# A change to a kernel

A Trainium2 kernel in Tile for eight cores. Each change is traced through the code before it is run; then its result is given, and at the end why.

## The inputs

From the reference program:

~~~python
D_MODEL = 1024
BATCH = 1
SEQ = 512
DEPTH = 1
CHUNK = 64
EPS = 1e-6
GMLP_BLOCK = 128
GMLP_GROUPS = 4
GMLP_GROUP_DIM = 128
GMLP_WIDTH = GMLP_GROUPS * GMLP_GROUP_DIM
HG_HEADS = 8
HG_DK = 128
HG_DV = D_MODEL // HG_HEADS
HG_WIDTH = HG_HEADS * HG_DK
HG_VWIDTH = HG_HEADS * HG_DV
N_BRANCH = 2
D_FF = 4 * D_MODEL
IN_SPLITS = (GMLP_WIDTH, GMLP_WIDTH, HG_WIDTH, HG_WIDTH, HG_VWIDTH, HG_VWIDTH, D_MODEL, D_MODEL)
IN_COLS = sum(IN_SPLITS)
DEPTH_2 = 2
N_A = DEPTH_2 // 2
N_B = DEPTH_2 - N_A
N_HEADS = 16
HEAD_DIM = D_MODEL // N_HEADS
CONV_W = 3
D_FF_2 = 2816
Q_BLOCK = 128
_drawn_inputs = setup_float32
def setup_float32(seed=0):
    out = dict(first_inputs(seed))
    for name, value in second_inputs(seed + 1).items():
        if name != "x":
            out[name + "_2"] = value
    return out
def setup_float32(seed=0):
    import zlib
    import numpy as np
    out = dict(_drawn_inputs(seed))
    spreads = {}
    factors = {'gmlp_ln_g': 3.265,
     'gmlp_ln_b': 8.0,
     'gmlp_bs': 2.757,
     'hg_norm_g': 2.942,
     'attn_norm_2': 3.383,
     'ffn_norm_2': 5.384,
     'kv_norm_2': 28.985,
     'k_norm_2': 31.997,
     'q_norm_2': 27.439}
    for name, (base, spread) in spreads.items():
        noise = np.random.default_rng([zlib.crc32(name.encode()), seed]).standard_normal(out[name].shape)
        drawn = base * np.exp(spread * noise) if base else spread * noise
        out[name] = __import__('jax').numpy.asarray(drawn.astype(out[name].dtype))
    for name, factor in factors.items():
        out[name] = (out[name] * factor).astype(out[name].dtype)
    return out
def setup_inputs():
    return {k: jnp.asarray(v).astype(jnp.bfloat16) for k, v in setup_float32(0).items()}
~~~

## The kernel

This version passes the check below. Parts that the changes do not touch are left out, as marked.

~~~python
import concourse.bass as bass
from concourse import mybir
F32 = mybir.dt.float32
F16 = mybir.dt.float16
BF = mybir.dt.bfloat16
ACT = mybir.ActivationFunctionType
OP = mybir.AluOpType
AX = mybir.AxisListType
RG = [list(range(8))]
ALL8 = ("core_a", "core_b", "hbm")
EPS = 1e-6
def input_shard_spec():
    return {
        "gmlp_ln_g": (None, ALL8),
        "gmlp_ln_b": (None, ALL8),
        "gmlp_ws": (None, ("core_a", "core_b"), None, None),
        "gmlp_bs": (None, ("core_a", "core_b"), None),
        "w_up_a": (None, None, ALL8),
        "w_up_b": (None, None, ALL8),
        "w_out": (None, None, ALL8),
        "norm_ffn": (None, ALL8),
        "w_ff1": (None, None, ALL8),
# ... lines 23 to 33 left out
SEGS = ((0, 256), (256, 256))
def kernel(tc, ins, outs):
    from contextlib import ExitStack
    with ExitStack() as es:
        Kern(tc, ins, outs[0], es).build()
def weave(lag, a, b):
    for _ in range(lag):
        next(a, None)
    live = [a, b]
# ... lines 43 to 49 left out
    def __init__(self, i, t0, W, prev):
        self.i, self.t0, self.W, self.prev = i, t0, W, prev
        self.NT, self.NC = W // 128, W // 32
        self.tiles = range(t0 // 128, (t0 + W) // 128)
class Kern:
    def __init__(self, tc, ins, out, es):
        self.tc, self.nc, self.ins, self.out, self.es = tc, tc.nc, ins, out, es
        self.uid = 0
        op = lambda n, **k: es.enter_context(tc.tile_pool(name=n, bufs=1, **k))
        self.cp, self.wp, self.agp, self.rot = op("const"), op("weights"), op("ag"), op("rot")
        self.pp = op("ps", space=bass.MemoryType.PSUM)
    def id(self):
        self.uid += 1
        return self.uid
    def a(self, s, shape, dt, name):
        return self.ap_.tile(shape, dt, name="%s_%d" % (name, s.i))
    def r2(self, s, shape, dt, tag):
        return self.ap_.tile(shape, dt, name="%s_%d" % (tag, self.id()), tag=tag, bufs=len(SEGS))
    def xt(self, s):
        return self.rot.tile([128, s.W], F32, name="xres_%d" % self.id(), tag="xres", bufs=5)
    def r(self, shape, dt, tag="t"):
        n = 1
        for d in shape[1:]:
            n *= d
        by = n * mybir.dt.size(dt)
        cls, bufs = ("w2k", 8) if by > 1024 else ("w1k", 24) if by > 512 else ("w5h", 8) if by > 64 else ("tiny", 24)
        return self.rot.tile(shape, dt, name="%s_%d" % (tag, self.id()), tag=cls, bufs=bufs)
    def ps(self, shape, dt=F32):
        return self.pp.tile(list(shape), dt, name="ps_%d" % self.id(), tag="ps", bufs=7)
    def warm(self, n):
        for _ in range(n):
            self.mm(self.wps[:], self.idb[:], self.wrow[:], True, True)
    def mm(self, out, lhsT, rhs, start, stop):
        return self.nc.tensor.matmul(out, lhsT, rhs, start=start, stop=stop)
    def kmm(self, out, wfn, rfn, n):
        for j in range(n):
            self.mm(out, wfn(j), rfn(j), j == 0, j == n - 1)
    def act(self, out, in_, f, **kw):
        return self.nc.scalar.activation(out, in_, f, **kw)
    def tt(self, out, a, b, op, eng=None):
        return (eng or self.nc.vector).tensor_tensor(out, a, b, op)
    def stt(self, out, in0, s, in1, op0, op1):
        return self.nc.vector.scalar_tensor_tensor(out, in0, s, in1, op0, op1)
    def ts(self, out, in0, s1, op0, s2=None, op1=OP.bypass, eng=None):
        return (eng or self.nc.vector).tensor_scalar(out, in0, s1, s2, op0, op1)
    def agt(self, shape, dt, tag):
        pool = self.ap_ if tag in ("fin", "agm") else self.agp
        return pool.tile(shape, dt, name="%s_%d" % (tag, self.id()), tag=tag, bufs={"ag": 5, "fin": 4, "agm": 1}.get(tag, 2))
    def gather(self, s, srcs, stream):
        outs = [self.agt([src.shape[0], 8] + list(src.shape[1:]), dt, tag) for src, dt, tag in srcs]
        with self.tc.collective(replica_groups=RG, shared_outs=[o[:] for o in outs], sems=len(srcs), stream="%s%d" % (stream, s.i)) as cc:
            incs = [cc.remote_dma_broadcast_einops(o[:], src, remote_sem=sem, repeat="R p f -> S p R f")
                    for o, (src, _, _), sem in zip(outs, srcs, cc.sems)]
            for o, inc, sem in zip(outs, incs, cc.sems):
                cc.wait_inc(sem, inc, acquire=[o[:]])
        return outs
    def a2a(self, s, src, F, dt, tag):
        o = self.agt([128, 8, F], dt, tag)
        with self.tc.collective(replica_groups=RG, shared_outs=[o[:]], sems=1, stream="m%d" % s.i) as cc:
            (recv,) = cc.sems
            inc = cc.remote_dma_broadcast_einops(o[:], src, remote_sem=recv, rearrange="R p S f -> S p R f")
            cc.wait_inc(recv, inc, acquire=[o[:]])
        return o
    def later(self, src, shape, name, parts=None):
        t = self.wp.tile(shape, BF, name=name)
        for dst, sr in (parts(t) if parts else [(t[:], src)]):
            self.pending.append((t, dst, sr))
        return t
    def pump(self, n=1):
        for t, dst, src in self.pending[:n]:
            self.nc.vector.memset(dst[0:1, 0:1] if len(dst.shape) == 2 else dst[0:1, 0:1, 0:1], 0.0)
            self.nc.sync.dma_start(dst, src, allow_slow_non_contiguous=dst.shape[-1] < 16)
        del self.pending[:n]
    def table(self, name):
        self.nc.scalar.preload_act_table_set(name)
    def load(self, src, shape, name, pool=None):
        t = (pool or self.wp).tile(shape, BF, name=name)
        self.nc.sync.dma_start(t[:], src)
        return t
    def consts(self):
        nc, cp = self.nc, self.cp
        self.idf = cp.tile([128, 128], F32, name="idf")
# ... lines 132 to 134 left out
        self.nhalf = cp.tile([128, 8], F32, name="nhalf")
        nc.gpsimd.memset(self.nhalf[:], -0.5)
        self.epsc = cp.tile([128, 1], F32, name="epsc")
        nc.vector.memset(self.epsc[:], EPS)
        self.idb = cp.tile([128, 128], BF, name="idb")
        nc.vector.tensor_copy(self.idb[:], self.idf[:])
        self.idh = cp.tile([128, 128], F16, name="idh")
        nc.vector.tensor_copy(self.idh[:], self.idf[:])
        self.wrow = cp.tile([128, 512], BF, name="wrow")
        nc.gpsimd.memset(self.wrow[:], 1.0)
        self.wps = self.pp.tile([128, 512], F32, name="wps", tag="warm", bufs=1)
        self.c32 = cp.tile([128, 128], F32, name="c32")
        nc.vector.memset(self.c32[:], 32.0)
        self.id32 = cp.tile([128, 128], F32, name="id32")
        self.ts(self.id32[:], self.idf[:], 32.0, OP.mult)
        self.onesb = cp.tile([128, 128], BF, name="onesb")
        nc.vector.memset(self.onesb[:], 1.0)
        self.onerow = cp.tile([128, 256], F32, name="onerow")
        nc.vector.memset(self.onerow[:], 1.0)
    def consts2(self):
        nc, cp = self.nc, self.cp
        self.tri = cp.tile([128, 32], F32, name="tri")
        nc.gpsimd.memset(self.tri[:], 1.0)
        for r in range(4):
            s = slice(32 * r, 32 * r + 32)
            nc.gpsimd.affine_select(out=self.tri[s, :], in_=self.tri[s, :], compare_op=OP.is_ge, fill=0.0, base=0,
                                    pattern=[[1, 32]], channel_multiplier=-1)
        self.cmask = cp.tile([128, 128], BF, name="cmask")
        nc.gpsimd.memset(self.cmask[:], 0.0)
        nc.gpsimd.affine_select(out=self.cmask[:], in_=self.cmask[:], compare_op=OP.is_ge, fill=-1e30, base=0,
                                pattern=[[-1, 128]], channel_multiplier=1)
        self.blk = cp.tile([128, 128], BF, name="blk")
        nc.vector.memset(self.blk[:], 0.0)
        nc.vector.memset(self.blk[0:64, 0:64], 1.0)
        nc.vector.memset(self.blk[64:128, 64:128], 1.0)
        self.sel = cp.tile([2, 2, 128], F32, name="sel")
        nc.gpsimd.tensor_copy(self.sel[:], self.idf[0:2, 0:2].unsqueeze(2).to_broadcast([2, 2, 128]))
    def loads(self):
        nc, ins = self.nc, self.ins
        b1 = self.ap_
        gm8 = self.cp.tile([8, 128], BF, name="gm8")
        nc.scalar.dma_start(gm8[:], ins["norm_mix"][0, :].rearrange("(j p) -> j p", p=128))
        self.x4 = []
        for t in range(4):
            self.x4.append(self.load(ins["x"][0, 128 * t:128 * t + 128, :], [128, 1024], "x4_%d" % t, b1))
        pid = self.pid = nc.sync.partition_id()
        wi = ins["w_in"]
        def win(base, n, name):
            return self.load(wi[0, :, bass.ds(pid * n + base, n)].rearrange("(j p) n -> p j n", p=128), [128, 8, n], name, b1)
        self.wzf = win(2048, 128, "wzf")
        self.wzq = win(1024, 128, "wzq")
        self.wzi = win(3072, 128, "wzi")
        self.wzv = win(512, 64, "wzv")
        self.wzu = win(0, 64, "wzu")
        self.wzo = win(4096, 128, "wzo")
        self.wga = win(5120, 128, "wga")
        self.wgb = win(6144, 128, "wgb")
        p = self.ps((128, 8), BF)
        nc.tensor.transpose(p[:], gm8[:], self.idb[0:8, 0:8])
        self.g_mix = self.cp.tile([128, 8], F32, name="g_mix")
        nc.vector.tensor_copy(self.g_mix[:], p[:])
        vr = self.vr = self.cp.tile([64, 128], BF, name="vrow")
        nc.vector.memset(vr[:], 0.0)
        d = lambda r, n, src, c0=0, c1=128: nc.sync.dma_start(vr[r:r + n, c0:c1], src)
        d(0, 1, ins["hg_norm_g"][0:1, :])
        d(1, 1, ins["norm_ffn"][0:1, :])
        d(2, 1, ins["final_norm"][:].unsqueeze(0))
        d(3, 1, ins["attn_norm_2"][0:1, bass.ds(pid * 128, 128)])
        d(4, 2, ins["ffn_norm_2"][:, :])
        d(6, 3, ins["a_conv_2"][0])
        for m in range(3):
            n = 128 if m < 2 else 96
            d(9 + 6 * m, 6, ins["ffn_conv_2"][:, :, 128 * m:128 * m + n].rearrange("l i c -> (l i) c"), 0, n)
        d(27, 1, ins["kv_norm_2"][bass.ds(pid * 128, 128)].unsqueeze(0))
        d(28, 1, ins["attn_norm_2"][1:2, bass.ds(pid * 128, 128)])
        d(43, 1, ins["b_f_2"][:].unsqueeze(0), 0, 2)
        d(46, 1, ins["gmlp_ln_g"][0:1, :], 0, 64)
        d(47, 1, ins["gmlp_ln_b"][0:1, :], 0, 64)
        for h in range(2):
            d(44, 1, ins["k_norm_2"][:].unsqueeze(0), 64 * h, 64 * h + 64)
            d(45, 1, ins["q_norm_2"][0:1, :], 64 * h, 64 * h + 64)
        self.bsrow = b1.tile([64, 128], BF, name="bsrow")
        nc.sync.dma_start(self.bsrow[:], ins["gmlp_bs"][0, 0:1, :].to_broadcast([64, 128]))
        ws = self.ws = self.load(ins["gmlp_ws"][0, 0], [128, 128], "ws", b1)
        self.xown = self.load(ins["x"][0, :, bass.ds(pid * 128, 128)].rearrange("(t p) c -> p t c", p=128), [128, 4, 128], "xown", b1)
        self.wupa = self.load(ins["w_up_a"][0].rearrange("(j p) n -> p j n", p=64), [64, 8, 128], "wupa")
        self.wupb = self.std("w_up_b", 1024, 128)
        self.wout = self.std("w_out", 1024, 128)
        self.wff1 = self.std("w_ff1", 1024, 512)
        self.pending = []
        w2 = ins["w_ff2"][0].rearrange("(j p) n -> p j n", p=128)
        self.wff2 = self.later(None, [128, 4, 1024], "wff2", lambda t: [(t[:, 0:2], w2[:, 0:2]), (t[:, 2:4], w2[:, 2:4])])
        ai = ins["a_w_in_2"]
        self.wain = [self.later(ai[0, :, bass.ds(pid * 128 + 1024 * i, 128)].rearrange("(j p) n -> p j n", p=128), [128, 8, 128], "wain%d" % i) for i in range(3)]
        self.waout = self.later(ins["a_w_out_2"][0].rearrange("(j p) n -> p j n", p=128), [128, 8, 128], "waout")
        self.wup, self.wdn = [], []
        self.ffw(0)
    def loads1(self):
        nc, b1, vr, ws = self.nc, self.ap_, self.vr, self.ws
        p = self.ps((128, 64), BF)
        nc.tensor.transpose(p[:], vr[:], self.idb[0:64, 0:64])
        vc = self.cp.tile([128, 64], F32, name="vcol")
        nc.vector.tensor_copy(vc[:], p[:])
        c = lambda i, n=128: vc[0:n, i:i + 1]
        self.g_hg, self.g_ffn, self.g_fin = c(0), c(1), c(2)
        self.g_f = [c(4), c(5)]
        self.cv_a = [c(6 + i) for i in range(3)]
        self.cv_f = [[[c(9 + 6 * m + 3 * l + i) for i in range(3)] for m in range(3)] for l in range(2)]
        self.g_kvo, self.g_q1o = c(27), c(28)
        self.bf_c, self.kn_c = c(43, 2), c(44)
        self.qn_c = self.cp.tile([128, 1], F32, name="qn_c")
        self.ts(self.qn_c[:], c(45), 0.125, OP.mult)
        self.g_ffn_h = self.cp.tile([128, 1], F32, name="g_ffn_h")
        self.ts(self.g_ffn_h[:], c(1), 0.5, OP.mult)
        self.g_ffn_h = self.g_ffn_h[:]
        self.gfa = self.cp.tile([128, 1], F32, name="gfa")
        self.tt(self.gfa[:], c(2), c(3), OP.mult)
        wtp = self.ps((128, 128), BF)
        nc.tensor.transpose(wtp[:], ws[:], self.idb[:])
        self.wsT = b1.tile([128, 128], BF, name="wsT")
        nc.vector.tensor_copy(self.wsT[:], wtp[:])
        nc.vector.memset(self.wsT[64:128, 0:64], 0.0)
        rsp = self.ps((64, 128))
        self.mm(rsp[:], self.onesb[:, 0:64], self.wsT[:], True, True)
        self.ln_g = c(46, 64)
        self.lnD = b1.tile([64, 128], F32, name="lnD")
        self.stt(self.lnD[:], rsp[:], c(47, 64), self.bsrow[:], OP.mult, OP.add)
    def std(self, n, K, cols, pool=None):
        return self.load(self.ins[n][0].rearrange("(j p) n -> p j n", p=128), [128, K // 128, cols], "w_" + n, pool)
    def ffw(self, l):
        nc, pid = self.nc, self.pid
        fu, fd = self.ins["ffn_w_up_2"], self.ins["ffn_w_down_2"]
        self.wup.append([self.later(fu[l, :, bass.ds(pid * 352 + 2816 * i, 352)].rearrange("(j p) n -> p j n", p=128), [128, 8, 352], "wup%d%d" % (l, i)) for i in range(2)])
        self.wdn.append(self.later(None, [128, 3, 1024], "wdn%d" % l, lambda t: [
            (t[:, 0:2, :], fd[l, 0:256, :].rearrange("(j p) n -> p j n", p=128)), (t[0:96, 2, :], fd[l, 256:352, :])]))
    def loads2(self):
        nc, ins, pid = self.nc, self.ins, self.pid
        kv, qg = ins["w_kvf_2"], ins["b_w_qg_2"]
        ld = lambda src, n, c: self.later(src[:, bass.ds(pid * 128 + c, 128)].rearrange("(j p) n -> p j n", p=128), [128, 8, 128], n)
        raw = {"k": ld(kv, "wk", 0), "v": ld(kv, "wv", 1024), "q": ld(qg[0], "wq", 0), "g": ld(qg[0], "wg", 1024)}
        raw["f"] = self.later(kv[:, bass.ds(pid * 2 + 2048, 2)].rearrange("(j p) n -> p j n", p=128), [128, 8, 2], "wf")
        self.wbout = self.later(ins["b_w_out_2"][0].rearrange("(j p) n -> p j n", p=128), [128, 8, 128], "wbout")
        self.ffw(1)
        self.fw = raw
    def rpow(self, ss, add, w):
        r = self.r([128, w], F32, "rs_r")
        t = self.r([128, w], F32, "rs_t")
        self.ts(t[:], ss, add, OP.add)
        self.nc.gpsimd.tensor_tensor(r[:], t[:], self.nhalf[:, 0:w], OP.pow)
        return r
    def diag(self, s, r4):
        dg = self.r([128, s.NT, 128], F32, "diag")
        self.tt(dg[:], self.idf[:].unsqueeze(1).to_broadcast([128, s.NT, 128]), r4.unsqueeze(2).to_broadcast([128, s.NT, 128]), OP.mult)
        return dg
    def spread(self, s, dg):
        p = self.ps((128, s.W))
        self.mm(p[:], self.c32[:], dg[:].rearrange("p a b -> p (a b)"), True, True)
        return p
    def rb1(self, s):
        s.r4 = self.rpow(self.sums(s)[:], 1024 * EPS, s.NT)
    def rb2(self, s):
        s.dg = self.diag(s, s.r4[:])
    def rb3(self, s):
        p = self.spread(s, s.dg)
        s.rb = self.r([128, s.W], F32, "rbc")
        self.act(s.rb[:], p[:], ACT.Copy)
    def scaled_x(self, s, *gs):
        s.xg = []
        for g in gs:
            xg = self.r([128, s.W], F32, "xg")
            self.act(xg[:], s.x[:], ACT.Copy, scale=g)
            s.xg.append(xg)
    def send(self, s, mm, half, g, more=()):
        p = mm(s)
        yield
# ... lines 310 to 336 left out
    def sends(self, A, B, warm1, warm2, warm3, *args, **kw):
        a, b = self.send(A, *args, **kw), self.send(B, *args, **kw)
        next(a)
        next(a)
        self.warm(warm1)
        next(b)
        next(a, None)
        next(b)
        self.warm(warm2)
        next(b, None)
        self.warm(warm3)
    def wmm(self, w, src):
        def mm(s):
            p, rhs = self.ps((128, s.W)), src(s)
            self.kmm(p[:], lambda j: w[:, j, :], lambda j: rhs[:, j, :], 8)
            return p
        return mm
    def sums(self, s):
        ss = self.r([128, s.ss.shape[2]], F32, "st_sum")
        self.nc.vector.tensor_reduce(ss[:], s.ss[:].rearrange("p r t -> p t r"), axis=AX.X, op=OP.add)
        return ss
    def rs(self, s):
        p = self.ps((128, s.W))
        self.kmm(p[:], lambda j: self.idh[:], lambda j: s.o[:, j, :], 8)
        return p
    def b1_in(self, s):
        nc = self.nc
        ss = self.r([128, s.NT], F32, "ss1")
        for k, t in enumerate(s.tiles):
            junk = self.r([128, 1024], BF, "junk")
            if k % 2 == 0:
                self.act(junk[:], self.x4[t][:], ACT.Square, accum_out=ss[:, k:k + 1])
            else:
                nc.vector.tensor_tensor_reduce(junk[:], self.x4[t][:], self.x4[t][:], 1.0, 0.0, OP.mult, OP.add, ss[:, k:k + 1])
        s.r1 = self.rpow(ss[:], 1024 * EPS, s.NT)
    def b1_dh(self, s):
        r1 = s.r1
        dh = s.dh = self.r([128, s.NT, 2, 128], BF, "dh")
        for k in range(s.NT):
            self.ts(dh[:, k, 0, :], self.id32[:], r1[:, k:k + 1], OP.mult)
            self.stt(dh[:, k, 1, :], self.id32[:], r1[:, k:k + 1], dh[:, k, 0, :], OP.mult, OP.subtract)
    def b1_hT(self, s):
        dh = s.dh
        hT = s.hT = self.a(s, [128, 8, s.W], F16, "hT")
        for j in range(8):
            p = self.ps((128, s.W))
            for k, t in enumerate(s.tiles):
                for q in range(2):
                    self.mm(p[:, 128 * k:128 * k + 128], self.x4[t][:, 128 * j:128 * j + 128], dh[:, k, q, :], q == 0, q == 1)
            if j % 2:
                self.act(hT[:, j, :], p[:], ACT.Copy, scale=self.g_mix[:, j:j + 1])
            else:
                self.ts(hT[:, j, :], p[:], self.g_mix[:, j:j + 1], OP.mult)
    def proj(self, s, w, m=128):
        o = self.ps((m, s.W))
        self.kmm(o[:], lambda j: w[:, j, :], lambda j: s.hT[:, j, :], 8)
        return o
    def tproj(self, s, w, n):
        o = self.ps((128, s.NT, n))
        for t in range(s.NT):
            for j in range(8):
                self.mm(o[:, t, :], s.hT[:, j, 128 * t:128 * t + 128], w[:, j, :], j == 0, j == 7)
        return o
    def b1_proj(self, s):
        nc, W, NT = self.nc, s.W, s.NT
        zf = self.proj(s, self.wzf)
        zfc = s.zfc = self.a(s, [128, W], F32, "zfc")
        self.ts(zfc[:], zf[:], -40.0, OP.max)
        L = self.softplus_neg(s, zfc[:], "Lf")
        zi = self.tproj(s, self.wzi, 128)
        C = s.C = self.a(s, [128, W], F32, "C")
        init = s.prev.C[:, s.prev.W - 1:s.prev.W] if s.prev else 0.0
        nc.vector.tensor_tensor_scan(C[:], self.onerow[:, 0:W], L[:], init, OP.mult, OP.add)
        C3 = s.C3 = self.v3(C)
        zl = self.r([128, W], F32, "zl")
        self.tt(zl[:], zfc[:], L[:], OP.add, nc.gpsimd)
        t1 = s.t1 = self.a(s, [128, W], F32, "hg1")
        self.tt(self.v3(t1), C3[:, :, 15:16].to_broadcast([128, s.NC, 32]), C3, OP.subtract)
        kx = self.r([128, W], F32, "kx")
        self.tt(kx[:], t1[:], zl[:], OP.add)
        kt0 = self.r([128, W], F32, "kt0")
        self.act(kt0[:], kx[:], ACT.Exp, scale=-1.0)
        v = s.v = self.a(s, [128, NT, 128], F32, "v")
        self.act(v[:], zi[:], ACT.Copy)
        kt = s.kt = self.a(s, [128, W], F32, "kt")
        self.ts(kt[:], kt0[:], 1e18, OP.min)
        NC = s.NC
        dm = self.r([128, NC], F32, "dm")
        if s.prev:
            self.tt(dm[:, 0:1], s.prev.C3[:, s.prev.NC - 1, 15:16], C3[:, 0, 15:16], OP.subtract)
        else:
            nc.vector.memset(dm[:, 0:1], 0.0)
        self.tt(dm[:, 1:NC], C3[:, 0:NC - 1, 15], C3[:, 1:NC, 15], OP.subtract)
        s.dd = self.a(s, [128, NC], F32, "dd")
        self.act(s.dd[:], dm[:], ACT.Exp)
    def v3(self, t):
        return t[:].rearrange("p (c s) -> p c s", s=32)
    def b1_zq(self, s):
        zq = self.proj(s, self.wzq)
        s.zqc = self.a(s, [128, s.W], F32, "zqc")
        self.ts(s.zqc[:], zq[:], -40.0, OP.max)
    def hg_q(self, s):
        W = s.W
        Lq = self.softplus_neg(s, s.zqc[:], "Lq")
        t1q = self.r([128, W], F32, "hg1q")
        self.tt(t1q[:], s.t1[:], Lq[:], OP.subtract)
        Eq = self.r([128, W], F32, "Eq")
        self.act(Eq[:], t1q[:], ACT.Exp)
        qt = s.qt = self.a(s, [128, W], F32, "qt")
        self.stt(qt[:], Eq[:], 1e18, s.zqc[:], OP.min, OP.mult)
        s.qh = self.a(s, [128, W], F32, "qh")
        self.tt(self.v3(s.qh), self.v3(qt), s.dd[:].unsqueeze(2).to_broadcast([128, s.NC, 32]), OP.mult)
    def b1_zvu(self, s):
        W, NT = s.W, s.NT
        z = self.ps((128, 512))
        s.zv, s.zu = z[:, 0:64 * NT].rearrange("p (t c) -> p t c", t=NT), z[0:64, 64 * NT:64 * NT + W]
        for t in range(NT):
            for j in range(8):
                self.mm(s.zv[:, t, :], s.hT[:, j, 128 * t:128 * t + 128], self.wzv[:, j, :], j == 0, j == 7)
        self.kmm(s.zu, lambda j: self.wzu[:, j, :], lambda j: s.hT[:, j, :], 8)
    def b1_gelu(self, s):
        self.act(self.gv[:, s.t0 // 128:s.t0 // 128 + s.NT, :], s.zv, ACT.Gelu)
        self.act(self.u[:, s.t0:s.t0 + s.W], s.zu, ACT.Gelu)
    def b1_ga(self, s):
        ga = self.proj(s, self.wga)
        s.tga = self.a(s, [128, s.W], F32, "tga")
        self.act(s.tga[:], ga[:], ACT.Tanh, scale=0.5)
    def b1_gb(self, s):
        gb = self.proj(s, self.wgb)
        s.tgb = self.a(s, [128, s.W], F32, "tgb")
        self.act(s.tgb[:], gb[:], ACT.Tanh, scale=0.5)
    def b1_zo(self, s):
        zo = self.proj(s, self.wzo)
        s.zoc = self.a(s, [128, s.W], F32, "zoc")
        self.ts(s.zoc[:], zo[:], -40.0, OP.max)
    def b1_x(self, s):
        p = self.ps((128, s.W), BF)
        for k, t in enumerate(s.tiles):
            self.nc.tensor.transpose(p[:, 128 * k:128 * k + 128], self.xown[:, t, :], self.idb[:])
        s.x = self.xt(s)
        self.act(s.x[:], p[:], ACT.Copy)
    def softplus_neg(self, s, z, name):
        e = self.r([128, s.W], F32, "spe")
        self.act(e[:], z, ACT.Exp, scale=-1.0)
        L = self.a(s, [128, s.W], F32, name)
        self.act(L[:], e[:], ACT.Ln, bias=1.0)
        return L
    def hg_core(self, s):
        nc, W, NT, NC = self.nc, s.W, s.NT, s.NC
        kt, v = s.kt, s.v
        kTp = self.ps((128, W))
        for t in range(NT):
            nc.tensor.transpose(kTp[:, 128 * t:128 * t + 128], kt[:, 128 * t:128 * t + 128], self.idf[:])
        kT = self.a(s, [128, W], F32, "kT")
        nc.vector.tensor_copy(kT[:], kTp[:])
        kvp = [self.ps((128, NT, 128)) for _ in range(4)]
        for t in range(NT):
            for r in range(4):
                q = slice(32 * r, 32 * r + 32)
                self.mm(kvp[r][:, t, :], kT[q, 128 * t:128 * t + 128], v[q, t, :], True, True)
        s.kvp = kvp
    def hg_score(self, s):
        nc, NT, NC, kt, qt = self.nc, s.NT, s.NC, s.kt, s.qt
        A = self.ps((128, NT, 32))
        for c in range(NC):
            t, r = c // 4, c % 4
            self.mm(A[32 * r:32 * r + 32, t, :], kt[:, 32 * c:32 * c + 32], qt[:, 32 * c:32 * c + 32], True, True)
        Abd = self.a(s, [128, NT, 128], F32, "Abd")
        nc.gpsimd.memset(Abd[:], 0.0)
        s.Abd = Abd
        for r in range(4):
            q = slice(32 * r, 32 * r + 32)
            self.tt(Abd[q, :, q], A[q, :, :], self.tri[q, :].unsqueeze(1).to_broadcast([32, NT, 32]), OP.mult)
    def hg_state(self, s):
        nc, NT, NC, dd, kvp = self.nc, s.NT, s.NC, s.dd, s.kvp
        T = s.T = self.a(s, [128, NC, 128], F32, "T")
        last = (lambda c: s.prev.T[:, s.prev.NC - 1, :] if c == 0 else T[:, c - 1, :])
        for c in range(NC):
            t, r = c // 4, c % 4
            if c == 0 and not s.prev:
                nc.vector.tensor_copy(T[:, 0, :], kvp[0][:, 0, :])
            else:
                self.stt(T[:, c, :], last(c), dd[:, c:c + 1], kvp[r][:, t, :], OP.mult, OP.add)
        s.last = last
    def hg_out(self, s):
        nc, W, NT, NC = self.nc, s.W, s.NT, s.NC
        v, Abd, last = s.v, s.Abd, s.last
        op_ = self.ps((128, W))
        for t in range(NT):
            self.mm(op_[:, 128 * t:128 * t + 128], v[:, t, :], Abd[:, t, :], True, False)
            for r in range(4):
                c = 4 * t + r
                if c or s.prev:
                    self.mm(op_[:, 32 * c:32 * c + 32], last(c), s.qh[:, 32 * c:32 * c + 32], False, r == 3)
        yield
        osq = self.r([128, W], BF, "sq")
        self.act(osq[:], op_[:], ACT.Square)
        og = self.r([128, W], F32, "ogx")
        self.stt(og[:], op_[:], self.g_hg, s.zoc[:], OP.mult, OP.mult)
        yield
        oss = self.ps((128, W))
        self.mm(oss[:], self.onesb[:], osq[:], True, True)
        lo = self.r([128, W], F32, "lo")
        self.act(lo[:], oss[:], ACT.Ln, scale=1.0 / 128, bias=self.epsc[:])
        ea = self.r([128, W], F32, "ea")
        self.stt(ea[:], lo[:], 0.5, s.Lo[:], OP.mult, OP.add)
        eb = self.r([128, W], F32, "eb")
        self.act(eb[:], ea[:], ACT.Exp, scale=-1.0)
        of = self.r([128, W], F16, "of")
        self.tt(of[:], og[:], eb[:], OP.mult)
        (s.oag,) = self.gather(s, [(of[:], F16, "ag")], "m")
    def gmlp(self):
        nc, gv = self.nc, self.gv
        st = self.r([128, 2, 4], F32, "lnst")
        nc.vector.tensor_reduce(st[:, 0, :], gv[:], axis=AX.X, op=OP.add)
        gsq = self.r([128, 4, 64], F32, "gsq")
        self.tt(gsq[:], gv[:], gv[:], OP.mult)
        nc.vector.tensor_reduce(st[:, 1, :], gsq[:], axis=AX.X, op=OP.add)
        (self.stg,) = self.gather(self.all, [(st[:].rearrange("p a b -> p (a b)"), F32, "stag")], "g")
    def gmlp2(self):
        nc, NT, gv = self.nc, 4, self.gv
        ln = self.r([128, 2 * NT], F32, "lnsum")
        nc.vector.tensor_reduce(ln[:], self.stg[:].rearrange("p r s -> p s r"), axis=AX.X, op=OP.add)
        mu = self.r([128, NT], F32, "mu")
        self.ts(mu[:], ln[:, 0:NT], 1.0 / 512, OP.mult)
        m2 = self.r([128, NT], F32, "m2")
        self.tt(m2[:], mu[:], mu[:], OP.mult)
        var = self.r([128, NT], F32, "var")
        self.stt(var[:], ln[:, NT:2 * NT], 1.0 / 512, m2[:], OP.mult, OP.subtract)
        self.mu, self.rl = mu, self.rpow(var[:], EPS, NT)
    def gmlp3(self):
        nc, NT, gv, mu, rl = self.nc, 4, self.gv, self.mu, self.rl
        nmr = self.r([128, NT], F32, "nmr")
        self.stt(nmr[:], mu[:], -1.0, rl[:], OP.mult, OP.mult)
        n1 = self.r([128, NT, 64], F16, "n1")
        for t in range(NT):
            self.act(n1[:, t, :], gv[:, t, :], ACT.Identity, scale=rl[:, t:t + 1], bias=nmr[:, t:t + 1])
        mx = self.ps((64, 512))
        for t in range(NT):
            self.mm(mx[:, 128 * t:128 * t + 128], n1[:, t, :], self.wsT[:], True, True)
        mb = self.r([64, 512], F32, "mb")
        self.stt(mb[:].rearrange("p (t q) -> p t q", t=NT), mx[:].rearrange("p (t q) -> p t q", t=NT), self.ln_g,
                 self.lnD[:].unsqueeze(1).to_broadcast([64, NT, 128]), OP.mult, OP.add)
        gm = self.r([64, 512], F16, "gm")
        self.tt(gm[:], mb[:], self.u[:], OP.mult)
        (self.gmag,) = self.gather(self.all, [(gm[:], F16, "agm")], "g")
    def b1_up(self, s):
        W = s.W
# ... lines 585 to 595 left out
    def evac(self, i, out, in_):
        if i % 2:
            self.act(out, in_, ACT.Copy)
        else:
            self.nc.vector.tensor_copy(out, in_)
    def ff1(self, s, ms):
        s.ffp = getattr(s, "ffp", [])
        for m in ms:
            p = self.ps((128, s.W))
            s.ffp.append(p)
            self.kmm(p[:], lambda j: self.wff1[:, j, 128 * m:128 * m + 128], lambda j: s.h[:, j, :], 8)
    def ff1_act(self, s):
        W = s.W
        s.ffa = a = self.a(s, [128, 4, W], F16, "ffact")
        for m in range(4):
            z = self.r([128, W], F32, "ffz")
            self.stt(z[:], s.ffp[m][:], 0.0, s.rb[:], OP.max, OP.mult)
            self.act(a[:, m, :], z[:], ACT.Square)
# ... lines 614 to 626 left out
    def ff2(self, s):
        W, a = s.W, s.ffa
        parts = self.r2(s, [128, 8, W], F16, "parts")
        for d in range(8):
            p = self.ps((128, W))
            self.kmm(p[:], lambda j: self.wff2[:, j, 128 * d:128 * d + 128], lambda j: a[:, j, :], 4)
            self.evac(d, parts[:, d, :], p[:])
        s.o = self.a2a(s, parts[:], s.W, F16, "ag")
    def l0_mm(self, s, i):
        p = self.ps((128, s.W))
        self.kmm(p[:], lambda j: self.wain[i][:, j, :], lambda j: s.h[:, j, :], 8)
        return p
    def l0_rr1(self, s):
        NT = s.NT
        s.sum2 = ss = self.sums(s)
        t = self.r([128, NT], F32, "l0t")
        self.stt(t[:], ss[:, 0:NT], EPS, ss[:, NT:2 * NT], OP.mult, OP.add)
        s.r2 = self.rpow(t[:], 1024 * EPS * EPS, NT)
    def l0_rr2(self, s):
        s.dg = self.diag(s, s.r2[:])
    def l0_rr3(self, s):
        p = self.spread(s, s.dg)
        s.rr2, s.rr = self.r([128, s.W], F32, "rr2"), self.r([128, s.W], F32, "rr")
        self.act(s.rr2[:], p[:], ACT.Square)
        self.act(s.rr[:], p[:], ACT.Copy)
    def l0_ch0(self, s, p1, p2):
        cs = self.r([128, s.W], F32, "cs")
        self.act(cs[:], p1[:], ACT.Copy)
        s.ch0 = self.r([128, s.W], F32, "ch0")
        self.tt(s.ch0[:], p2[:], cs[:], OP.mult)
    def l0_u(self, s, p0):
        W = s.W
# ... lines 659 to 668 left out
    def l0_x(self, s):
        r1 = self.rpow(s.sum2[:, 0:s.NT], 1024 * EPS, s.NT)
        r1b = self.spread(s, self.diag(s, r1[:]))
        x2 = self.xt(s)
        self.stt(x2[:], r1b[:], self.g_fin, s.x[:], OP.mult, OP.mult)
        s.x = x2
        self.scaled_x(s, self.g_f[0])
    def l0_pair(self, A, B):
        a1, a2 = self.l0_mm(A, 1), self.l0_mm(A, 2)
        self.l0_rr1(A)
        self.l0_rr2(A)
        self.l0_ch0(A, a1, a2)
        self.l0_rr3(A)
        a0 = self.l0_mm(A, 0)
        self.l0_rr1(B)
        b1 = self.l0_mm(B, 1)
        self.l0_u(A, a0)
        self.l0_rr2(B)
        self.l0_rr3(B)
        b2 = self.l0_mm(B, 2)
        self.l0_ch0(B, b1, b2)
        b0 = self.l0_mm(B, 0)
        self.l0_u(B, b0)
        self.l0_x(A)
        self.l0_x(B)
    def halo(self, s, dst, src):
        if s.prev:
            self.nc.vector.tensor_copy(dst, src)
        else:
            self.nc.vector.memset(dst, 0.0)
    def conv(self, s, src, taps, out, n):
        W = s.W
        t0 = self.r([128, W], F32, "cv0")
        self.act(t0[0:n, :], src[0:n, 2:2 + W], ACT.Copy, scale=taps[2][0:n, :])
        t1 = self.r([128, W], F32, "cv1")
        self.stt(t1[0:n, :], src[0:n, 1:1 + W], taps[1][0:n, :], t0[0:n, :], OP.mult, OP.add)
        self.stt(out, src[0:n, 0:W], taps[0][0:n, :], t1[0:n, :], OP.mult, OP.add)
    def up(self, s, l, i, m):
        n = self.FN[m]
        w = self.wup[l][i]
        p = self.ps((n, s.W))
        self.kmm(p[:], lambda j: w[:, j, 128 * m:128 * m + n], lambda j: s.h[:, j, :], 8)
        return p
    FN = (128, 128, 96)
    def ffn_conv(self, s, l, pa):
        W, rb = s.W, s.rb
# ... lines 715 to 728 left out
    def ffn_gate(self, s, l, pg):
        W, cv = s.W, s.cv
        s.g = g = self.a(s, [128, 3, W], F16, "ffg%d" % l)
        for m, n in enumerate(self.FN):
            self.tt(cv[m][0:n, :], cv[3 + m][0:n, :], s.rb[0:n, :], OP.mult)
            self.tt(g[0:n, m, :], pg[m][:], cv[m][0:n, :], OP.mult)
    def ffn_pair(self, A, B, l):
        a = [self.up(A, l, 0, 0), self.up(A, l, 0, 1)]
        self.rb1(A)
        self.rb2(A)
        self.rb3(A)
        a.append(self.up(A, l, 0, 2))
        self.rb1(B)
        b = [self.up(B, l, 0, 0)]
        self.ffn_conv(A, l, a)
        self.pump(2)
        self.rb2(B)
        self.rb3(B)
        b += [self.up(B, l, 0, 1), self.up(B, l, 0, 2)]
        ag = [self.up(A, l, 1, m) for m in range(3)]
        self.ffn_conv(B, l, b)
        self.ffn_gate(A, l, ag)
        bg = [self.up(B, l, 1, m) for m in range(3)]
        self.ffn_gate(B, l, bg)
    def down(self, s, l):
        W, g = s.W, s.g
# ... lines 755 to 763 left out
    def l1_tiles(self):
        A = self.ap_.tile
        self.nb = [A([128, 512], F32, name="nb%d" % h) for h in range(2)]
        self.kn = A([128, 512], F16, name="kn")
        self.vs = A([128, 4, 128], F16, name="vs")
    def l1_proj(self, s):
        nc, W, NT, h = self.nc, s.W, s.NT, s.h
        sl = slice(s.t0, s.t0 + W)
        def proj(nm, o):
            self.kmm(o, lambda j: self.fw[nm][:, j, :], lambda j: (s.hq if nm in "qg" else h)[:, j, :], 8)
        pf = self.ps((2, W))
# ... lines 775 to 807 left out
        init = s.prev.c[:, s.prev.W - 1:s.prev.W] if s.prev else 0.0
# ... lines 809 to 833 left out
    def l1_score(self, s):
        nc = self.nc
        s.P = []
        for k, i in enumerate(s.tiles):
            for hd in range(2):
                hs = slice(64 * hd, 64 * hd + 64)
                n = 128 * (i + 1)
                S = self.ps((128, n))
# ... lines 842 to 848 left out
                P = self.r([128, 512], F16, "sP")
# ... lines 850 to 852 left out
    def l1_att(self, s):
# ... lines 854 to 856 left out
        for u, (P, rsum) in enumerate(s.P):
# ... lines 858 to 866 left out
            PT = self.r([128, 512], F16, "sPT")
# ... lines 868 to 878 left out
    def down_last(self, s):
        nc, g, dn, NT = self.nc, s.g, self.wdn[1], s.NT
# ... lines 881 to 886 left out
        for t in range(NT):
            for hf in range(2):
                p = self.ps((128, 512))
                for m in range(3):
                    n = 128 if m < 2 else 96
                    self.mm(p[:], g[0:n, m, 128 * t:128 * t + 128], dn[0:n, m, 512 * hf:512 * hf + 512], m == 0, m == 2)
                self.evac(hf, parts[:, 4 * hf:4 * hf + 4, 128 * t:128 * t + 128], p[:].rearrange("p (d c) -> p d c", d=4))
        s.o = self.a2a(s, parts[:], s.W, F16, "ag")
    def finish(self, s):
        p = self.rs(s)
        o = self.r([128, s.W], BF, "fin")
        self.tt(o[:], p[:], s.xtok[:], OP.add)
        gs = self.gather(s, [(o[:, 128 * k:128 * k + 128], BF, "fin") for k in range(s.NT)], "m")
        for k, t in enumerate(s.tiles):
            (self.nc.sync if k % 2 == 0 else self.nc.scalar).dma_start(
                self.out[0, 128 * t:128 * t + 128, :], gs[k][:].rearrange("p r c -> p (r c)"))
    def build(self):
        segs = []
        for i, (t0, W) in enumerate(SEGS):
            segs.append(Seg(i, t0, W, segs[-1] if segs else None))
        def each(*fs):
            for f in fs:
                for s in segs:
                    f(s)
        with self.tc.manual_schedule():
            self.table("natural_log_exp_and_others")
            self.consts()
            with self.tc.tile_pool(name="b1", bufs=1, reuse_waits="tile") as self.ap_:
                self.loads()
                each(self.b1_in)
                each(self.b1_dh, self.b1_hT)
                self.consts2()
                self.gv = self.ap_.tile([128, 4, 64], F32, name="gv")
                self.u = self.ap_.tile([64, 512], F32, name="u")
                A, B = segs
                self.all = Seg(9, 0, 512, None)
                self.b1_proj(A)
                self.b1_zq(A)
                self.b1_proj(B)
                self.b1_zq(B)
                self.hg_core(A)
                self.hg_q(A)
                self.b1_zo(A)
                self.hg_core(B)
                self.hg_state(A)
                self.pump(2)
                self.hg_q(B)
                self.b1_zo(B)
                self.hg_score(A)
                self.hg_state(B)
                self.hg_score(B)
                for s in segs:
                    s.Lo = self.softplus_neg(s, s.zoc[:], "Lo")
                self.table("gelu_and_others")
                each(self.b1_zvu, self.b1_gelu)
                self.pump(2)
                self.gmlp()
                self.loads1()
                hA, hB = self.hg_out(A), self.hg_out(B)
                each(self.b1_ga)
                next(hA)
                self.b1_gb(A)
                next(hB)
                self.b1_gb(B)
                self.table("natural_log_exp_and_others")
                next(hA)
                next(hB)
                self.pump(2)
                self.gmlp2()
                next(hA, None)
                self.gmlp3()
                next(hB, None)
                self.pump(5)
                each(self.b1_x)
                for s in segs:
                    self.scaled_x(s, self.g_ffn)
                each(self.b1_up)
                self.warm(2)
                self.sends(A, B, 2, 2, 0, self.wmm(self.wout, lambda s: s.mag), True, [self.g_ffn_h])
            self.wp = self.es.enter_context(self.tc.tile_pool(name="w2", bufs=1, reuse_waits="tile"))
            self.ap_ = self.es.enter_context(self.tc.tile_pool(name="b2", bufs=1, reuse_waits="tile"))
            self.loads2()
            self.l1_tiles()
            self.pump(5)
            self.ff_pair(A, B)
            for s in segs:
                self.scaled_x(s, self.gfa[:])
            each(self.ff2)
            self.warm(2)
            self.sends(A, B, 2, 3, 0, self.rs, False, [self.gfa[:]], more=[self.g_fin])
            self.l0_pair(A, B)
            self.pump(1)
            self.table("silu_and_others")
            self.warm(2)
            self.sends(A, B, 2, 3, 0, self.wmm(self.waout, lambda s: s.uag), False, [self.g_f[0]])
            self.ffn_pair(A, B, 0)
            for s in segs:
                self.scaled_x(s, self.g_kvo, self.g_q1o)
            each(lambda s: self.down(s, 0))
            self.table("natural_log_exp_and_others")
            self.warm(2)
            self.sends(A, B, 2, 3, 0, self.rs, False, [self.g_kvo, self.g_q1o])
            self.pump(9)
            weave(2, self.l1_proj(A), self.l1_proj(B))
            for s in segs:
                self.scaled_x(s, self.g_f[1])
            each(self.l1_score, self.l1_att)
            self.table("silu_and_others")
            self.warm(2)
            self.sends(A, B, 2, 3, 0, self.wmm(self.wbout, lambda s: s.oag), False, [self.g_f[1]])
            self.ffn_pair(A, B, 1)
            each(self.down_last)
            self.warm(2)
            each(self.finish)
~~~

## The check

Each version is built for the chip and then run in the instruction-level simulator with its race detector on. The run must end, and the outputs must be finite and agree with the reference within bounds. A version can fail by a data race, a semaphore race, a deadlock, NaN or inf, wrong values, a read of memory that it has not written, or a refusal by the build. The simulator fills memory that was never written with NaN and refuses most reads of bytes that still belong to an earlier tile. Tile gives a tile its slot at its first write; tiles of one tag take their slots in the order in which the code first writes them, while other ready work may be reordered; a deadlock over slots is found when the kernel is built.

## Change 1, to the kernel above

~~~diff
--- before.py
+++ after.py
@@ -375,10 +375,12 @@
         for k in range(s.NT):
             self.ts(dh[:, k, 0, :], self.id32[:], r1[:, k:k + 1], OP.mult)
             self.stt(dh[:, k, 1, :], self.id32[:], r1[:, k:k + 1], dh[:, k, 0, :], OP.mult, OP.subtract)
-    def b1_hT(self, s):
+    def b1_hT(self, s, js):
         dh = s.dh
-        hT = s.hT = self.a(s, [128, 8, s.W], F16, "hT")
-        for j in range(8):
+        if js[0] == 0:
+            s.hT = self.a(s, [128, 8, s.W], F16, "hT")
+        hT = s.hT
+        for j in js:
             p = self.ps((128, s.W))
             for k, t in enumerate(s.tiles):
                 for q in range(2):
@@ -397,53 +399,62 @@
             for j in range(8):
                 self.mm(o[:, t, :], s.hT[:, j, 128 * t:128 * t + 128], w[:, j, :], j == 0, j == 7)
         return o
-    def b1_proj(self, s):
-        nc, W, NT = self.nc, s.W, s.NT
-        zf = self.proj(s, self.wzf)
-        zfc = s.zfc = self.a(s, [128, W], F32, "zfc")
-        self.ts(zfc[:], zf[:], -40.0, OP.max)
-        L = self.softplus_neg(s, zfc[:], "Lf")
-        zi = self.tproj(s, self.wzi, 128)
-        C = s.C = self.a(s, [128, W], F32, "C")
+    def zf_mm(self, s):
+        s.zf = self.proj(s, self.wzf)
+    def zf_ev(self, s):
+        s.zfc = self.a(s, [128, s.W], F32, "zfc")
+        self.ts(s.zfc[:], s.zf[:], -40.0, OP.max)
+        s.L = self.softplus_neg(s, s.zfc[:], "Lf")
+    def zi_mm(self, s):
+        s.zi = self.tproj(s, self.wzi, 128)
+    def hg_C(self, s):
+        C = s.C = self.a(s, [128, s.W], F32, "C")
         init = s.prev.C[:, s.prev.W - 1:s.prev.W] if s.prev else 0.0
-        nc.vector.tensor_tensor_scan(C[:], self.onerow[:, 0:W], L[:], init, OP.mult, OP.add)
-        C3 = s.C3 = self.v3(C)
-        zl = self.r([128, W], F32, "zl")
-        self.tt(zl[:], zfc[:], L[:], OP.add, nc.gpsimd)
+        self.nc.vector.tensor_tensor_scan(C[:], self.onerow[:, 0:s.W], s.L[:], init, OP.mult, OP.add)
+        s.C3 = self.v3(C)
+        s.zl = self.r([128, s.W], F32, "zl")
+        self.tt(s.zl[:], s.zfc[:], s.L[:], OP.add, self.nc.gpsimd)
+    def hg_t(self, s):
+        W, C3 = s.W, s.C3
         t1 = s.t1 = self.a(s, [128, W], F32, "hg1")
         self.tt(self.v3(t1), C3[:, :, 15:16].to_broadcast([128, s.NC, 32]), C3, OP.subtract)
         kx = self.r([128, W], F32, "kx")
-        self.tt(kx[:], t1[:], zl[:], OP.add)
-        kt0 = self.r([128, W], F32, "kt0")
-        self.act(kt0[:], kx[:], ACT.Exp, scale=-1.0)
-        v = s.v = self.a(s, [128, NT, 128], F32, "v")
-        self.act(v[:], zi[:], ACT.Copy)
-        kt = s.kt = self.a(s, [128, W], F32, "kt")
-        self.ts(kt[:], kt0[:], 1e18, OP.min)
-        NC = s.NC
+        self.tt(kx[:], t1[:], s.zl[:], OP.add)
+        s.kt0 = self.r([128, W], F32, "kt0")
+        self.act(s.kt0[:], kx[:], ACT.Exp, scale=-1.0)
+        s.v = self.a(s, [128, s.NT, 128], F32, "v")
+        self.act(s.v[:], s.zi[:], ACT.Copy)
+    def hg_k(self, s):
+        s.kt = self.a(s, [128, s.W], F32, "kt")
+        self.ts(s.kt[:], s.kt0[:], 1e18, OP.min)
+    def hg_d(self, s):
+        NC, C3 = s.NC, s.C3
         dm = self.r([128, NC], F32, "dm")
         if s.prev:
             self.tt(dm[:, 0:1], s.prev.C3[:, s.prev.NC - 1, 15:16], C3[:, 0, 15:16], OP.subtract)
         else:
-            nc.vector.memset(dm[:, 0:1], 0.0)
+            self.nc.vector.memset(dm[:, 0:1], 0.0)
         self.tt(dm[:, 1:NC], C3[:, 0:NC - 1, 15], C3[:, 1:NC, 15], OP.subtract)
         s.dd = self.a(s, [128, NC], F32, "dd")
         self.act(s.dd[:], dm[:], ACT.Exp)
     def v3(self, t):
         return t[:].rearrange("p (c s) -> p c s", s=32)
-    def b1_zq(self, s):
-        zq = self.proj(s, self.wzq)
+    def zq_mm(self, s):
+        s.zq = self.proj(s, self.wzq)
+    def zq_ev(self, s):
         s.zqc = self.a(s, [128, s.W], F32, "zqc")
-        self.ts(s.zqc[:], zq[:], -40.0, OP.max)
-    def hg_q(self, s):
+        self.ts(s.zqc[:], s.zq[:], -40.0, OP.max)
+    def hg_q1(self, s):
         W = s.W
         Lq = self.softplus_neg(s, s.zqc[:], "Lq")
         t1q = self.r([128, W], F32, "hg1q")
-        self.tt(t1q[:], s.t1[:], Lq[:], OP.subtract)
-        Eq = self.r([128, W], F32, "Eq")
-        self.act(Eq[:], t1q[:], ACT.Exp)
+        self.tt(t1q[:], s.t1[:], Lq[:], OP.subtract, self.nc.gpsimd)
+        s.Eq = self.r([128, W], F32, "Eq")
+        self.act(s.Eq[:], t1q[:], ACT.Exp)
+    def hg_q2(self, s):
+        W = s.W
         qt = s.qt = self.a(s, [128, W], F32, "qt")
-        self.stt(qt[:], Eq[:], 1e18, s.zqc[:], OP.min, OP.mult)
+        self.stt(qt[:], s.Eq[:], 1e18, s.zqc[:], OP.min, OP.mult)
         s.qh = self.a(s, [128, W], F32, "qh")
         self.tt(self.v3(s.qh), self.v3(qt), s.dd[:].unsqueeze(2).to_broadcast([128, s.NC, 32]), OP.mult)
     def b1_zvu(self, s):
@@ -465,10 +476,11 @@
         gb = self.proj(s, self.wgb)
         s.tgb = self.a(s, [128, s.W], F32, "tgb")
         self.act(s.tgb[:], gb[:], ACT.Tanh, scale=0.5)
-    def b1_zo(self, s):
-        zo = self.proj(s, self.wzo)
+    def zo_mm(self, s):
+        s.zo = self.proj(s, self.wzo)
+    def zo_ev(self, s):
         s.zoc = self.a(s, [128, s.W], F32, "zoc")
-        self.ts(s.zoc[:], zo[:], -40.0, OP.max)
+        self.ts(s.zoc[:], s.zo[:], -40.0, OP.max)
     def b1_x(self, s):
         p = self.ps((128, s.W), BF)
         for k, t in enumerate(s.tiles):
@@ -481,20 +493,20 @@
         L = self.a(s, [128, s.W], F32, name)
         self.act(L[:], e[:], ACT.Ln, bias=1.0)
         return L
-    def hg_core(self, s):
-        nc, W, NT, NC = self.nc, s.W, s.NT, s.NC
-        kt, v = s.kt, s.v
+    def hg_kT(self, s):
+        nc, W, kt = self.nc, s.W, s.kt
         kTp = self.ps((128, W))
-        for t in range(NT):
+        for t in range(s.NT):
             nc.tensor.transpose(kTp[:, 128 * t:128 * t + 128], kt[:, 128 * t:128 * t + 128], self.idf[:])
-        kT = self.a(s, [128, W], F32, "kT")
-        nc.vector.tensor_copy(kT[:], kTp[:])
-        kvp = [self.ps((128, NT, 128)) for _ in range(4)]
+        s.kT = self.a(s, [128, W], F32, "kT")
+        self.act(s.kT[:], kTp[:], ACT.Copy)
+    def hg_kv(self, s):
+        NT, kT, v = s.NT, s.kT, s.v
+        s.kvp = [self.ps((128, NT, 128)) for _ in range(4)]
         for t in range(NT):
             for r in range(4):
                 q = slice(32 * r, 32 * r + 32)
-                self.mm(kvp[r][:, t, :], kT[q, 128 * t:128 * t + 128], v[q, t, :], True, True)
-        s.kvp = kvp
+                self.mm(s.kvp[r][:, t, :], kT[q, 128 * t:128 * t + 128], v[q, t, :], True, True)
     def hg_score(self, s):
         nc, NT, NC, kt, qt = self.nc, s.NT, s.NC, s.kt, s.qt
         A = self.ps((128, NT, 32))
@@ -502,7 +514,7 @@
             t, r = c // 4, c % 4
             self.mm(A[32 * r:32 * r + 32, t, :], kt[:, 32 * c:32 * c + 32], qt[:, 32 * c:32 * c + 32], True, True)
         Abd = self.a(s, [128, NT, 128], F32, "Abd")
-        nc.gpsimd.memset(Abd[:], 0.0)
+        nc.vector.memset(Abd[:], 0.0)
         s.Abd = Abd
         for r in range(4):
             q = slice(32 * r, 32 * r + 32)
@@ -548,9 +560,9 @@
     def gmlp(self):
         nc, gv = self.nc, self.gv
         st = self.r([128, 2, 4], F32, "lnst")
+        gsq = self.r([128, 4, 64], F32, "gsq")
+        self.act(gsq[:], gv[:], ACT.Square)
         nc.vector.tensor_reduce(st[:, 0, :], gv[:], axis=AX.X, op=OP.add)
-        gsq = self.r([128, 4, 64], F32, "gsq")
-        self.tt(gsq[:], gv[:], gv[:], OP.mult)
         nc.vector.tensor_reduce(st[:, 1, :], gsq[:], axis=AX.X, op=OP.add)
         (self.stg,) = self.gather(self.all, [(st[:].rearrange("p a b -> p (a b)"), F32, "stag")], "g")
     def gmlp2(self):
@@ -914,55 +926,79 @@
             with self.tc.tile_pool(name="b1", bufs=1, reuse_waits="tile") as self.ap_:
                 self.loads()
                 each(self.b1_in)
-                each(self.b1_dh, self.b1_hT)
-                self.consts2()
+                each(self.b1_dh)
+                A, B = segs
+                self.all = Seg(9, 0, 512, None)
                 self.gv = self.ap_.tile([128, 4, 64], F32, name="gv")
                 self.u = self.ap_.tile([64, 512], F32, name="u")
-                A, B = segs
-                self.all = Seg(9, 0, 512, None)
-                self.b1_proj(A)
-                self.b1_zq(A)
-                self.b1_proj(B)
-                self.b1_zq(B)
-                self.hg_core(A)
-                self.hg_q(A)
-                self.b1_zo(A)
-                self.hg_core(B)
+                self.b1_hT(A, range(8))
+                self.b1_hT(B, range(4))
+                self.zf_mm(A)
+                self.b1_hT(B, range(4, 6))
+                self.zf_ev(A)
+                self.b1_hT(B, range(6, 8))
+                self.consts2()
+                self.zf_mm(B)
+                self.zi_mm(A)
+                self.hg_C(A)
+                self.zf_ev(B)
+                self.zq_mm(A)
+                self.hg_t(A)
+                self.hg_C(B)
+                self.hg_k(A)
+                self.zi_mm(B)
+                self.hg_kT(A)
+                self.hg_d(A)
+                self.zq_ev(A)
+                self.zq_mm(B)
+                self.hg_t(B)
+                self.hg_kv(A)
+                self.hg_k(B)
+                self.hg_d(B)
+                self.hg_kT(B)
+                self.zo_mm(A)
+                self.zo_ev(A)
+                self.hg_q1(A)
+                self.zo_mm(B)
                 self.hg_state(A)
-                self.pump(2)
-                self.hg_q(B)
-                self.b1_zo(B)
+                self.hg_kv(B)
+                self.hg_q2(A)
+                self.b1_zvu(A)
                 self.hg_score(A)
+                self.zq_ev(B)
+                self.hg_q1(B)
                 self.hg_state(B)
+                self.zo_ev(B)
+                self.b1_zvu(B)
+                self.table("gelu_and_others")
+                each(self.b1_gelu)
+                self.gmlp()
+                hA, hB = self.hg_out(A), self.hg_out(B)
+                self.hg_q2(B)
+                next(hA)
                 self.hg_score(B)
+                self.table("natural_log_exp_and_others")
+                next(hB)
                 for s in segs:
                     s.Lo = self.softplus_neg(s, s.zoc[:], "Lo")
-                self.table("gelu_and_others")
-                each(self.b1_zvu, self.b1_gelu)
-                self.pump(2)
-                self.gmlp()
                 self.loads1()
-                hA, hB = self.hg_out(A), self.hg_out(B)
-                each(self.b1_ga)
                 next(hA)
-                self.b1_gb(A)
+                next(hA, None)
                 next(hB)
-                self.b1_gb(B)
-                self.table("natural_log_exp_and_others")
-                next(hA)
-                next(hB)
-                self.pump(2)
+                next(hB, None)
                 self.gmlp2()
-                next(hA, None)
                 self.gmlp3()
-                next(hB, None)
-                self.pump(5)
+                self.table("silu_and_others")
+                each(self.b1_ga, self.b1_gb)
                 each(self.b1_x)
                 for s in segs:
                     self.scaled_x(s, self.g_ffn)
+                self.pump(2)
                 each(self.b1_up)
+                self.pump(7)
                 self.warm(2)
                 self.sends(A, B, 2, 2, 0, self.wmm(self.wout, lambda s: s.mag), True, [self.g_ffn_h])
+                self.pump(2)
             self.wp = self.es.enter_context(self.tc.tile_pool(name="w2", bufs=1, reuse_waits="tile"))
             self.ap_ = self.es.enter_context(self.tc.tile_pool(name="b2", bufs=1, reuse_waits="tile"))
             self.loads2()
@@ -976,7 +1012,6 @@
             self.sends(A, B, 2, 3, 0, self.rs, False, [self.gfa[:]], more=[self.g_fin])
             self.l0_pair(A, B)
             self.pump(1)
-            self.table("silu_and_others")
             self.warm(2)
             self.sends(A, B, 2, 3, 0, self.wmm(self.waout, lambda s: s.uag), False, [self.g_f[0]])
             self.ffn_pair(A, B, 0)
~~~

### Trace

Step 1. Hunks in order.
- `b1_hT` takes `js`. `s.hT` is made when `js[0] == 0`, with one "ps" tile per j.
- `b1_proj` becomes `zf_mm`, `zf_ev`, `zi_mm`, `hg_C`, `hg_t`, `hg_k` and `hg_d`. PSUM results are held in `s.zf` and `s.zi`; rotating tiles are held in `s.zl` and `s.kt0`.
- `b1_zq`, `hg_q` and `b1_zo` split into `zq_mm`/`zq_ev`, `hg_q1`/`hg_q2` and `zo_mm`/`zo_ev`. The `t1q` subtract moves to GpSimd.
- `hg_core` splits into `hg_kT` and `hg_kv`, and the `kT` copy moves to ScalarE.
- The `Abd` memset moves to VectorE, and the `gsq` square to ScalarE.
- `build` gets a new order, new table points and new pump counts. The later `silu_and_others` preload goes.

Step 2. Does `s.hT` exist in full before its readers? A calls `range(8)`. B calls `range(4)`, `range(4, 6)` and `range(6, 8)`, so the tile is made once and j = 0..7 are each written once. `zf_mm(A)` reads only A's `hT`. `zf_mm(B)` follows B's last part. This closes.

Step 3. New names, writer before reader.
- `s.zf`: `zf_mm` then `zf_ev`, on both segments.
- `s.L`: `zf_ev(A)` before `hg_C(A)`, and `zf_ev(B)` before `hg_C(B)`.
- `s.zi`: `zi_mm(A)` before `hg_t(A)`, and `zi_mm(B)` before `hg_t(B)`.
- `s.prev.C`: `hg_C(A)` precedes `hg_C(B)`.
- `s.kt`: `hg_k` precedes `hg_kT` on both.
- `s.dd`: `hg_d` precedes `hg_state` and `hg_q2` on both.
- `s.qt`: `hg_q2(A)` precedes `hg_score(A)`, and `hg_q2(B)` precedes `hg_score(B)`.

All are written first.

Step 4. The `hg_out` generators. Does the body bind `s.Abd`, `s.last` and `s.qh` too early? `hA, hB = ...` runs no body. The first `next(hA)` comes after `hg_score(A)`, `hg_state(A)` and `hg_q2(A)`. The first `next(hB)` comes after `hg_score(B)`. The second stage reads `self.g_hg`, which `loads1` sets just before the second `next(hA)`. The third reads `s.Lo`, made by the loop above `loads1`. `gmlp3` needs `wsT`, `ln_g` and `lnD`, also from `loads1`. No name is missing.

Step 5. Engine legality. The GpSimd subtract reads `s.t1` and `Lq`, both SBUF, and writes SBUF. The ScalarE copy of `kTp` reads PSUM, which the Trainium skill's PSUM page allows for ScalarE. `gsq` is SBUF to SBUF. The vector memset of `Abd` is SBUF. All are legal.

Step 6. Pump counts. `pending` after `loads` holds wff2 2, wain 3, waout 1, wup 2 and wdn 2, which is 10. The new pumps are 2 + 7 + 2 = 11, so the list is empty before `loads2`. The old pumps also summed to 11. Weights reach their tiles before `ff_pair`; its body is partly left out.

Step 7. Rotating SBUF. `zl`, `kt0` and `Eq` are 1024 bytes per partition, class `w1k` with 24 slots. Each segment holds at most a few of them across pieces, besides `dh`, so demand stays well under 24. Named tiles keep their names and sizes, so the space sum does not grow.

Step 8. Tables. `silu_and_others` now precedes the Tanh calls. Whether that set holds tanh is not stated by the Trainium skill, which only says the compiler back end puts in a load where an activation needs one. No value fault follows from the printed lines.

Step 9. PSUM slots: tag "ps" has `bufs=7`, and `wps` takes the eighth bank. Live tiles in code order:
- `zf_mm(B)`, `zi_mm(A)`: 2. `zf_ev(B)` frees one.
- `zq_mm(A)`: ziA, zqA. `hg_t(A)` frees ziA. `zi_mm(B)`: zqA, ziB. `hg_kT(A)`: 3, then 2. `zq_ev(A)`: ziB alone.
- `zq_mm(B)`: ziB, zqB. `hg_t(B)`: zqB alone.
- `hg_kv(A)`: zqB + 4 = 5. `hg_kT(B)`: 6, then 5. `zo_mm(A)`/`zo_ev(A)`: 6, then 5.
- `zo_mm(B)`: 6 (zqB, kvA ×4, zoB). `hg_state(A)`: zqB, zoB.
- `hg_kv(B)`: 6. `b1_zvu(A)`: 7 (zqB, zoB, kvB ×4, zA).
- `hg_score(A)`: `A = self.ps((128, NT, 32))` is the eighth.

Step 10. Who can free a slot for that eighth tile? zqB is freed by `zq_ev(B)`, zoB by `zo_ev(B)`, kvB by `hg_state(B)` and zA by `b1_gelu(A)`. All four stand after `hg_score(A)` in `build`. The first three are VectorE work. `hg_score(A)` itself puts on VectorE `self.tt(Abd[q, :, q], A[q, :, :], ...)`, which reads the eighth tile and precedes `zq_ev(B)`.

With VectorE kept in written order, the score matmul waits for `zq_ev(B)`, `zq_ev(B)` stands behind the mask multiplies, and these wait for the score matmul. The ScalarE way out closes too: `b1_gelu(A)` comes after `hg_q1(B)`, whose `softplus_neg` reads `s.zqc` from `zq_ev(B)`. That is a cycle.

Step 11. Does the older order show that eight live tiles are harmless? There `hg_core(B)` wrote four kv tiles while A's four were live, also 8. The releasing `hg_state(A)` was VectorE work with no earlier VectorE instruction that needed the blocked tile, so the VectorE queue could go on. That case carries no cycle and does not excuse this one.

Step 12. Could reordering break it? `zq_ev(B)` depends on data only from `zq_mm(B)`, so a scheduler free to lift ready work would run it before the mask multiplies and release a slot. The block is under `self.tc.manual_schedule()`, and the kernel places `warm` matmuls and interleaved pieces by hand, which makes sense only if each engine keeps the written order. The printed lines do not prove this, so a doubt remains.

Step 13. Later slots. After `hg_state(B)` and `zo_ev(B)` only zA and the second zvu tile stay live. `hg_out` and `loads1` then hold at most three or four. No further shortage appears.

Step 14. Weighing. Names, engines, pumps and SBUF slots close. The one fault is the eighth PSUM tile at `hg_score(A)`, whose every release stands behind its own reader. The forecast is a slot deadlock, found at build. The remaining chance of a pass lies in the scheduler lifting `zq_ev(B)` ahead.

Verdict before the run: it deadlocks (chance of passing: 35 in 100).

### Result

The version deadlocked.

~~~text
concourse.bass_interp.DeadlockException: Deadlock detected!
Tile ps_62_580 (needed by I-581, InstMatmult from kernel.py::83) is waiting for a slot of tag 'ps' of pool 'ps' (bufs=7); all of that tag's slots are held by ps_43_461, ps_56_521, ps_57_539, ps_58_540, ps_59_541, ps_60_542, ps_61_555.
If the tiles on a line above must be live at the same time, raise bufs= for their tag or give some of them another tag.
Core 0, ins I-582, InstMatmult from kernel.py::83 deadlocked waiting for instruction I-581, InstMatmult from kernel.py::83 to start in instruction I-582
Core 0, ins I-583, InstMatmult from kernel.py::83 deadlocked waiting for instruction I-582, InstMatmult from kernel.py::83 to start in instruction I-583
~~~

## Trying a fix

Steps 9 and 10 found it: `ps_62_580` is the score tile of `hg_score(A)`; the holders are zqB (`ps_43_461`), zoB (`ps_56_521`), kvB (`ps_57_539` to `ps_60_542`) and zA (`ps_61_555`). One must be released ahead of the mask multiplies; `zq_ev(B)` needs only finished work.

~~~diff
--- before.py
+++ after.py
@@ -965,6 +965,6 @@
                 self.hg_q2(A)
                 self.b1_zvu(A)
+                self.zq_ev(B)
                 self.hg_score(A)
-                self.zq_ev(B)
                 self.hg_q1(B)
                 self.hg_state(B)
~~~

`zq_ev(B)` now releases zqB on VectorE before the mask multiplies, so the score tile is the seventh live one beside zoB, four kvB and zA. That fits `bufs=7` with no slot spare. `hg_state(B)` and `zo_ev(B)` then free five, and the later stages need fewer. No tile or SBUF space is added. The left-out bodies and the moved activation tables remain the risk. Chance of passing: 85 in 100.

The patched version passed the check.

The run confirms that the swap removes the slot deadlock and that no second fault shows in the simulator; the patched version was not run on a chip. It cures the fault for the check. It gives up only the place of `zq_ev(B)` behind the mask multiplies, and seven of seven slots are in use at the score tile. Moving `zo_ev(B)` ahead of `hg_score(A)` would by the count also give seven (not run).

## Why change 1 failed

The deciding rule comes from Tile: a tile takes its slot at its first write and gives it back after its last access, so a full tag needs a release that does not queue behind the blocked tile's reader. Before the change, `b1_zq` and `b1_zo` each evacuated their projection at once, so neither result was live at `hg_score(A)`, and `b1_zvu` came after both scores.

On a chip. The build stops while the instructions are being ordered, so no program exists and nothing reaches a chip.

The trace in hindsight. The forecast was right. Steps 9 and 10 decided it: seven holders before the tile of `hg_score(A)`, and every release behind that tile's reader. One remark is false: step 6 says that the body of `ff_pair` is partly left out, but none of its lines is printed, so what it says of `ff_pair` cannot be checked. Step 12 rested on a guess about `manual_schedule()`; the result settles that no `zq_ev(B)` was lifted ahead to free a slot. The patched version passed, so the further shortage that step 13 denied did not appear.

To carry over. When a change splits a PSUM producer from its evacuation and reorders the pieces, count the live tiles of the tag at each new first write. If the count exceeds `bufs`, check that at least as many releases as it exceeds `bufs` by neither queue behind an instruction that needs the new tile nor wait for one through other engines.
